# A change to a kernel

A Trainium2 kernel in raw Bass. Each change is traced through the code before it is run; then its result is given, and at the end why.

## The inputs

From the reference program:

~~~python
D_MODEL = 1024
BATCH = 1
SEQ = 256
DEPTH = 1
N_META = 16
EPS = 1e-6
MLA_HEADS = 8
Q_LORA = 384
KV_LORA = 256
QK_NOPE = 64
QK_ROPE = 32
V_DIM = 64
ROPE_BASE = 10000.0
Q_BLOCK = 128
LRU_WIDTH = D_MODEL
LRU_BLOCKS = 8
LRU_BW = LRU_WIDTH // LRU_BLOCKS
CONV_WIDTH = 4
LRU_C = 8.0
N_EXPERTS = 32
TOP_K = 4
D_FF = D_MODEL
SWIGLU_ALPHA = 1.702
SWIGLU_LIMIT = 7.0
EXPERT_BLOCK = 128
OFF_CQ = 0
OFF_CKV = OFF_CQ + Q_LORA
OFF_KR = OFF_CKV + KV_LORA
OFF_RX = OFF_KR + QK_ROPE
OFF_RG = OFF_RX + LRU_WIDTH
OFF_GATE = OFF_RG + LRU_WIDTH
D_IN = OFF_GATE + 2 * D_MODEL
kernel_name = 'hybrid_mla_rglru_moe_meta'
_drawn_inputs = setup_inputs
def setup_inputs(seed: int = 0) -> dict:
    key = jax.random.key(seed)
    ks = jax.random.split(key, 32)
    f32 = jnp.float32
    def nrm(k, shape, scale):
        return jax.random.normal(k, shape, f32) * scale
    def gain(k, shape):
        return 1.0 + 0.01 * jax.random.normal(k, shape, f32)
    L = DEPTH
    a0 = jax.random.uniform(ks[13], (L, LRU_WIDTH), f32, 0.9, 0.999)
    return {
        'x': nrm(ks[0], (BATCH, SEQ, D_MODEL), 1.0),
        'meta_tokens': nrm(ks[1], (N_META, D_MODEL), 1.0),
        'norm_mix_g': gain(ks[2], (L, D_MODEL)),
        'w_in': nrm(ks[3], (L, D_MODEL, D_IN), D_MODEL ** -0.5),
        'b_gate': nrm(ks[4], (L, 2 * D_MODEL), 0.02),
        'q_norm_g': gain(ks[5], (L, Q_LORA)),
        'w_uq': nrm(ks[6], (L, Q_LORA, MLA_HEADS * (QK_NOPE + QK_ROPE)), Q_LORA ** -0.5),
        'kv_norm_g': gain(ks[7], (L, KV_LORA)),
        'w_ukv': nrm(ks[8], (L, KV_LORA, MLA_HEADS * (QK_NOPE + V_DIM)), KV_LORA ** -0.5),
        'w_ao': nrm(ks[9], (L, MLA_HEADS * V_DIM, D_MODEL), (MLA_HEADS * V_DIM) ** -0.5),
        'conv_w': nrm(ks[10], (L, CONV_WIDTH, LRU_WIDTH), CONV_WIDTH ** -0.5),
        'conv_b': nrm(ks[11], (L, LRU_WIDTH), 0.02),
        'w_rg_a': nrm(ks[12], (L, LRU_BLOCKS, LRU_BW, LRU_BW), LRU_BW ** -0.5),
        'b_rg_a': nrm(ks[14], (L, LRU_WIDTH), 0.02),
        'w_rg_x': nrm(ks[15], (L, LRU_BLOCKS, LRU_BW, LRU_BW), LRU_BW ** -0.5),
        'b_rg_x': nrm(ks[16], (L, LRU_WIDTH), 0.02),
        'rg_lambda': jnp.log(a0) - jnp.log1p(-a0),
        'w_ro': nrm(ks[17], (L, LRU_WIDTH, D_MODEL), LRU_WIDTH ** -0.5),
        'w_out': nrm(ks[18], (L, D_MODEL, D_MODEL), D_MODEL ** -0.5),
        'norm_ffn_g': gain(ks[19], (L, D_MODEL)),
        'w_router': nrm(ks[20], (L, D_MODEL, N_EXPERTS), D_MODEL ** -0.5),
        'b_router': nrm(ks[21], (L, N_EXPERTS), 0.01),
        'w_up': nrm(ks[22], (L, N_EXPERTS, D_MODEL, 2 * D_FF), D_MODEL ** -0.5),
        'b_up': nrm(ks[23], (L, N_EXPERTS, 2 * D_FF), 0.02),
        'w_down': nrm(ks[24], (L, N_EXPERTS, D_FF, D_MODEL), D_FF ** -0.5),
        'b_down': nrm(ks[25], (L, N_EXPERTS, D_MODEL), 0.02),
        'norm_final_g': gain(ks[26], (D_MODEL,)),
    }
def setup_inputs(seed=0):
    import zlib
    import numpy as np
    out = dict(_drawn_inputs(seed))
    spreads = {}
    factors = {'b_gate': 3.245,
     'q_norm_g': 4.503,
     'kv_norm_g': 3.686,
     'b_rg_a': 33.802,
     'b_rg_x': 13.977,
     'b_up': 5.218,
     'b_down': 20.99,
     'norm_final_g': 176.431,
     'conv_b': 3.084,
     'norm_ffn_g': 3.097,
     'b_router': 4.33}
    for name, (base, spread) in spreads.items():
        noise = np.random.default_rng([zlib.crc32(name.encode()), seed]).standard_normal(out[name].shape)
        drawn = base * np.exp(spread * noise) if base else spread * noise
        out[name] = __import__('jax').numpy.asarray(drawn.astype(out[name].dtype))
    for name, factor in factors.items():
        out[name] = (out[name] * factor).astype(out[name].dtype)
    return out
~~~

## The kernel

This version passes the check below. Parts that the changes do not touch are left out, as marked.

~~~python
import math
from contextlib import ExitStack
import numpy as np
import concourse.bass as bass
from concourse import mybir
F32 = mybir.dt.float32
I32 = mybir.dt.int32
ALU = mybir.AluOpType
ACT = mybir.ActivationFunctionType
AX_X = mybir.AxisListType.X
P = 128
D = 1024
# ... lines 13 to 23 left out
E = 32
# ... lines 25 to 33 left out
KT = D // P
QT = Q_LORA // P
KVT = KV_LORA // P
# ... lines 37 to 43 left out
SLOTS = 16
SLOT = 2048
CAP = 64
BLOCKS = SEQ // CAP
# ... lines 48 to 51 left out
HALVED = (0, 1, 2, 4, 5, 10, 11)
SECOND_HALVED = (6, 7, 8, 9, 10, 11)
UNITS_E = PER_EXPERT // SPAN
# ... lines 55 to 75 left out
def constants():
# ... lines 77 to 95 left out
    b[:, slice(*CB["slot_id"])] = np.arange(P) % CAP + 1
    n = np.arange(NCOL)
    b[:, slice(*CB["pick"])] = (n[None, :] % E == np.arange(P)[:, None] % E)
    b[:, slice(*CB["block_base"])] = CAP * (n // E)
    return a, b
def mixer_loads():
# ... lines 102 to 107 left out
    for g, kind in enumerate(("gr", "ro")):
# ... lines 109 to 115 left out
LOAD_AT = {(kind, a): n for n, (kind, a, w) in enumerate(LOADS)}
def landings(n):
    return sum(1 for j in range(n % SLOTS, n + 1, SLOTS) if j and LOADS[j][0] != "sum")
MIX_LANDINGS = [landings(M0 - SLOTS + (s - M0) % SLOTS) for s in range(SLOTS)]
def load_width(kind, w):
    return {"in": KT * w, "gr": 4 * w, "ro": 4 * w, "sum": 0, "uq": QT * w, "ukv": KVT * w, "ao": 4 * w, "out": 4 * w, "gates": 4 * P}[kind]
def pack_mixer(g):
    packed = np.zeros((M0, P, SLOT), np.float32)
    for n, (kind, a, w) in enumerate(LOADS):
        if kind == "sum":
            continue
# ... lines 127 to 145 left out
def layer(nc, x_in, xT_in, vec_in, ca_in, cb_in, w_mix, b_gate,
          w_router, b_router, w_exp, b_up, b_down, norm_final_g, out):
    with ExitStack() as ctx:
# ... lines 149 to 152 left out
        ring = sb("ring", [P, SLOTS, SLOT])
# ... lines 154 to 159 left out
        ps = ctx.enter_context(nc.psum_tensor("ps", [P, 8, 512], F32))
        at = [0]
        def view(n, start=None):
            a = at[0] if start is None else start
            if start is None:
# ... lines 165 to 191 left out
        S = view(2 * 2 * KEYS, gel_at + KT * SEQ + 128).rearrange("p (k c t) -> p k c t", k=2, c=2)
# ... lines 193 to 208 left out
        UNIT = SPAN * SLOT
        LATE = SPARE + 4 * UNIT
# ... lines 211 to 213 left out
        seventh = view(SLOT, LATE)
# ... lines 215 to 220 left out
        sel = view(2 * CAP, LATE + 4608).rearrange("p (b t) -> p b t", b=2)
        selm = view(TT * E, LATE + 4608 + CAP).rearrange("p (i e) -> p i e", i=TT)
# ... lines 223 to 225 left out
        actT2 = view(512, LATE + 4736).rearrange("p (j t) -> p j t", j=4)
# ... lines 227 to 241 left out
        w12_22 = view(SLOT, SPARE + UNIT + SLOT).rearrange("p (k n) -> p k n", k=4)
        w21_11 = view(SLOT, SPARE + 2 * UNIT).rearrange("p (k n) -> p k n", k=4)
        w11_22 = view(SLOT, SPARE + 3 * UNIT).rearrange("p (k n) -> p k n", k=4)
# ... lines 245 to 287 left out
        bdn = RING[3][:, SLOT + 1536:2 * SLOT]
# ... lines 289 to 331 left out
        slot_loaded = [sem(f"slot_loaded{s}") for s in range(SLOTS)]
        unit_loaded = [sem(f"unit{r}_loaded") for r in range(2 * UNITS_E)]
# ... lines 334 to 386 left out
        turn2_done, turn2_ready, y2_ready, last_scat = (
            sem(n) for n in ("turn2_done", "turn2_ready", "y2_ready", "last_scat"))
        f_sumsq, f_std, f_rs, gained, fin_dve, fin_act, out_stored = (
            sem(n) for n in ("f_sumsq", "f_std", "f_rs", "gained", "fin_dve", "fin_act", "out_stored"))
# ... lines 391 to 401 left out
        JOB = {job: n for n, job in enumerate(jobs)}
# ... lines 403 to 408 left out
        def _(spe):
            spe.dma_start(vec[:, :], vec_in[:, :]).then_inc(vec_in_s, 16)
            for c in range(4):
                q = SLOT // 4
                spe.dma_start(ring[:, 0, q * c:q * c + q], w_mix[0, :, q * c:q * c + q]).then_inc(head_in[c], 16)
            for n, (kind, a, w) in enumerate(LOADS):
                s = n % SLOTS
                if n == 0:
                    spe.wait_ge(head_in[1], 16)
                    continue
                if kind == "sum":
                    continue
                if n >= SLOTS:
                    spe.wait_ge(weights_used, n - SLOTS + 1)
                used = load_width(kind, w)
                spe.dma_start(ring[:, s, 0:used], w_mix[n, :, 0:used]).then_inc(slot_loaded[s], 16)
                if n == 5:
                    for k in range(TT):
                        spe.dma_start(X[:, k, :], x_in[0, P * k:P * k + P, :]).then_inc(x_in_s, 16)
            def fetch(n, c):
                r = UNITS_E * (n % 2) + c
                spe.dma_start(RING[r], w_exp[n, c // 2, :, UNIT * (c % 2):UNIT * (c % 2) + UNIT]).then_inc(unit_loaded[r], 16)
            def fetch_half(n, c, h):
                r = UNITS_E * (n % 2) + c
                a = UNIT * (c % 2) + SLOT * h
                spe.dma_start(RING[r][:, SLOT * h:SLOT * h + SLOT], w_exp[n, c // 2, :, a:a + SLOT]).then_inc(unit_loaded[r], 16)
            for c in range(6):
                spe.wait_ge(weights_used, M0 - SLOTS + SPAN * (c + 1))
                if c == 3:
                    fetch_half(0, 3, 0)
                    spe.dma_start(RING[3][:, SLOT:SLOT + 1536], w_exp[2, 1, :, UNIT + SLOT:UNIT + SLOT + 1536]).then_inc(ahead_in, 16)
                else:
                    fetch(0, c)
                if c == 2:
                    fetch_half(1, 0, 0)
            fetch_half(1, 5, 1)
            spe.wait_ge(recT_done, 4)
            fetch_half(1, 0, 1)
            fetch_half(1, 1, 0)
            spe.wait_ge(product_done, 1)
            fetch_half(1, 1, 1)
            spe.wait_ge(product_done, 2)
            fetch_half(1, 4, 0)
            spe.wait_ge(product_done, 3)
            fetch_half(1, 5, 0)
            for h in range(4):
                spe.wait_ge(weights_used, M0 - 4 + h + 1)
                fetch_half(1, 2 + h // SPAN, h % SPAN)
            fetch_half(1, 4, 1)
            spe.wait_ge(h_sumsq, TT + 1)
            spe.wait_ge(logT_done, TT)
            spe.dma_start(seventh, w_exp[0, 1, :, UNIT + SLOT:UNIT + 2 * SLOT]).then_inc(seventh_in, 16)
            for n in range(2, 8):
                for c in range(UNITS_E):
                    r = UNITS_E * (n % 2) + c
                    used = M0 + PER_EXPERT * (n - 2) + SPAN * c
                    if n == 2 and c == 3:
                        spe.wait_ge(weights_used, used + 1)
                        fetch_half(n, c, 0)
                        spe.wait_ge(gpickT_done, 1)
                        spe.dma_start(bdn, w_exp[2, 1, :, UNIT + SLOT + 1536:UNIT + 2 * SLOT]).then_inc(ahead_in, 16)
                    elif n < 4 and r in HALVED:
                        for h in range(SPAN):
                            spe.wait_ge(weights_used, used + h + 1)
                            fetch_half(n, c, h)
                    else:
                        spe.wait_ge(weights_used, used + SPAN)
                        fetch(n, c)
            def fetch_pair(it, u, p):
                spe.dma_start(PAIR[3 * (u % 2) + p], w_exp[it * UNROLL + (u + 8), p, :, :])\
                   .then_inc(pair_loaded[3 * (u % 2) + p], 16)
            with spe.Fori(0, PAIRED) as it:
                for u in range(UNROLL):
                    for p in range(3):
                        spe.wait_ge(weights_used, it * (UNROLL * PER_EXPERT) + (M0 + PER_EXPERT * (u + 6) + 4 * (p + 1)))
                        fetch_pair(it, u, p)
            for n, c in [(E - 4, c) for c in range(UNITS_E)] + [(E - 3, c) for c in range(UNITS_E)] \
                    + [(E - 2, c) for c in range(4)] + [(E - 1, c) for c in range(4)]:
                spe.wait_ge(weights_used, M0 + PER_EXPERT * (n - 2) + SPAN * (c + 1))
                fetch(n, c)
            def fetch_part(r, n, t, lo, hi):
                a = SLOT * (t % 2)
                return spe.dma_start(RING[r][:, a + lo:a + hi], w_exp[n, 2, :, SLOT * t + lo:SLOT * t + hi])
            for t in range(4):
                spe.wait_ge(weights_used, M0 + PER_EXPERT * (E - 4) + KT + t + 1)
# ... lines 494 to 504 stand in the diff
                with spe.Fori(0, BLOCKS - 1) as j:
                    with spe.Fori(0, E) as e:
                        spe.wait_ge(weights_used, j * (E * PER_EXPERT) + e * PER_EXPERT + (M0 + E * PER_EXPERT))
                        for c in range(UNITS_E):
                            spe.dma_start(RING[c], w_exp[e, c // 2, :, UNIT * (c % 2):UNIT * (c % 2) + UNIT])\
                               .then_inc(slot_loaded[c], 16)
                spe.wait_ge(more_done, (BLOCKS - 1) * E + 1)
            spe.wait_ge(gather_done, E)
            spe.dma_start(gfin, norm_final_g.rearrange("(a d) -> a d", a=1).broadcast_to([P, D])).then_inc(gfin_in, 16)
            for i, c, ready, count in ((0, 0, fin_dve, 1), (0, 1, fin_dve, 2), (1, 0, fin_dve, 3)):
                spe.wait_ge(ready, count)
                spe.dma_start(out[0, P * i:P * i + P, 512 * c:512 * c + 512], fin[:, i, 512 * c:512 * c + 512])\
                   .then_inc(out_stored, 16)
            spe.wait_ge(out_stored, 16 * 2 * TT)
        @block.tensor
        def _(pe):
            owed = [0]
            def settle(ins):
                if owed[0]:
                    ins.then_inc(weights_used, owed[0])
                    owed[0] = 0
            def slot_of(n):
                return n % SLOTS
            def wait_load(n):
                s = slot_of(n)
                pe.wait_ge(slot_loaded[s], 16 * landings(n))
            def wslot(n, k):
                return ring[:, slot_of(n), :].rearrange("p (k n) -> p k n", k=k)
            load_at = {}
            for n, (kind, a, w) in enumerate(LOADS):
                load_at[(kind, a)] = n
            def begin(job):
                n = JOB[job]
                if n >= 3:
                    pe.wait_ge(proj_read, n - 2)
                return n % 3
            def in_cols(c):
                for (kind, a), n in load_at.items():
                    if kind == "in" and a <= c < a + LOADS[n][2]:
                        return n, c - a, LOADS[n][2]
            def project(job, c, width, lo, hi, part=0, last=False, rows=xnT):
                n, o, w = in_cols(c)
                wait_load(n)
                b = begin(job)
                wv = ring[:, slot_of(n), 0:KT * w].rearrange("p (k n) -> p k n", k=KT)
                for k in range(KT):
                    ins = nc.tensor.matmul(ps[part:part + width, b, 0:hi - lo], wv[:, k, o:o + width],
                                           rows[:, k, lo:hi], start=(k == 0), stop=(k == KT - 1))
                    if k == 0:
                        settle(ins)
                ins.then_inc(proj_done, 1)
                if last:
                    owed[0] += 1
            def keep_clock(bank, n):
                for _ in range(n):
                    nc.tensor.matmul(ps[:, bank, 0:P], ones, ones, start=True, stop=True)
            pe.wait_ge(consts_set, 1)
            keep_clock(0, 10)
            Q = T // 4
            def token_sums(lo, hi):
                for k in range(lo, hi):
                    if k % 2 == 0:
                        pe.wait_ge(xsq_act, k // 2 + 1)
                    for q in range(4):
                        ins = nc.tensor.matmul(ps[32 * q:32 * q + 32, 7, 0:Q], ones[:, 0:32], xsq[:, k, Q * q:Q * q + Q],
                                               start=(k == 0), stop=(k == KT - 1))
                return ins
            wv = wslot(load_at[("in", 0)], KT)
            for k in range(KT):
                if k == 2:
                    token_sums(0, 4)
                if k == 6:
                    token_sums(4, KT).then_inc(xsum_done, 1)
                if k % 2 == 0:
                    pe.wait_ge(head_in[k // 2], 16)
                pe.wait_ge(xw_ready, k + 1)
                for i in range(2):
                    ins = nc.tensor.matmul(ps[:, i, 0:SEQ], wv[:, k, P * i:P * i + P], xw[:, k, N_META:T],
# ... lines 583 to 598 left out
            wv = ring[:, slot_of(n), 0:KT * w].rearrange("p (k n) -> p k n", k=KT)
            for k in range(KT):
                q = ROPE * (k % 4)
                ins = nc.tensor.matmul(ps[q:q + ROPE, b, 0:T], wv[:, k, o:o + ROPE], xnT[:, k, :], start=(k < 4), stop=(k >= 4))
# ... lines 603 to 618 left out
            for t in range(6):
# ... lines 620 to 622 left out
                wv = ring[:, slot_of(n), 0:QT * 384].rearrange("p (k n) -> p k n", k=QT)
                for k in range(QT):
                    ins = nc.tensor.matmul(ps[:, b, 0:SEQ], wv[:, k, P * (t % 3):P * (t % 3) + P], cq[:, k, :],
# ... lines 626 to 634 left out
            wv = wslot(n, KVT)
            for g in range(HEADS // 2):
                b = begin(("k", g))
                for k in range(KVT):
                    for c in range(2):
                        h = 2 * g + c
                        ins = nc.tensor.matmul(ps[NOPE * c:NOPE * c + NOPE, b, 0:T], wv[:, k, P * h:P * h + NOPE],
# ... lines 642 to 654 left out
            for t in range(2):
                b = begin(("v", t))
                for k in range(KVT):
                    ins = nc.tensor.matmul(ps[:, b, :].rearrange("p (h d) -> p h d", h=HEADS),
                                           ckv[:, k, N_META + P * t:N_META + P * t + P],
                                           wv[:, k, :].rearrange("p (h d) -> p h d", h=HEADS)[:, :, NOPE:P],
# ... lines 661 to 663 left out
            for c in range(2):
                for k in range(KVT):
                    for g in range(4):
                        h = 2 * g + c
                        ins = nc.tensor.matmul(ps[32 * g:32 * g + 32, b, VD * c:VD * c + VD],
                                               ckvm[:, k, c, :, :].rearrange("p c j -> p (c j)"),
                                               wv[:, k, P * h + NOPE:P * h + P], start=(k == 0), stop=(k == KVT - 1))
            ins.then_inc(proj_done, 1)
            owed[0] += 1
            def attention_step(s):
# ... lines 674 to 700 left out
                if 1 <= s <= NU:
# ... lines 702 to 705 left out
                    for c in range(2):
                        for j, at in enumerate((N_META, KEYS0 + N_META, KEYS0 + N_META + P)):
# ... lines 708 to 712 left out
            def lru_gates(p):
                n = load_at[("gates", 2 * p)]
                wait_load(n)
                wv = ring[:, slot_of(n), 0:4 * P].rearrange("p (g k n) -> p g k n", g=2, k=2)
                for g, name in ((0, "ra"), (1, "ri")):
                    for k in range(2):
# ... lines 719 to 721 left out
                        ins = nc.tensor.matmul(ps[:, b, 0:T], wv[:, g, k, :], xc[:, k, :], start=True, stop=True)
# ... lines 723 to 755 left out
            for g in range(2):
                n = load_at[("ao", 512 * g)]
                wait_load(n)
                wv = wslot(n, 4)
                for i in range(4):
                    b = branch_begin()
                    for k in range(4):
                        ins = nc.tensor.matmul(ps[:, b, 0:SEQ], wv[:, k, P * i:P * i + P], oT[:, k, :],
# ... lines 764 to 869 left out
            def up_bias(par, lo=0, hi=4):
                for q in range(lo, hi):
                    c, b = q % 2, q // 2
                    nc.tensor.matmul(ps[CAP * c:CAP * c + CAP, b, :], sel[E * q:E * q + E, par, :],
# ... lines 874 to 896 left out
            def scatter(i, rows, turned):
                for c in range(2):
                    ins = nc.tensor.matmul(ps[:, 4 + 2 * i + c, :], turned[CAP * c:CAP * c + CAP, i, :],
                                           rows[CAP * c:CAP * c + CAP, :], start=False, stop=True,
                                           skip_group_check=True)
                return ins
            def up(u, unit_of, at_start, between, own_last=False):
                for k in range(KT):
# ... lines 905 to 911 left out
                    for q in range(4):
                        c, b = q % 2, q // 2
                        ins = nc.tensor.matmul(ps[CAP * c:CAP * c + CAP, b, :], xeT[:, k, CAP * (u % 2):CAP * (u % 2) + CAP],
# ... lines 915 to 923 left out
            def down_step(wd, t, turned, bank):
                wv = wd.rearrange("p (k n) -> p k n", k=2)
                for k in range(2):
                    f = 2 * t + k
                    g, j = f // 4, f % 4
                    for c in range(2):
                        ins = nc.tensor.matmul(ps[CAP * c:CAP * c + CAP, bank, :], turned[:, j, CAP * g:CAP * g + CAP],
                                               wv[:, k, 512 * c:512 * c + 512], start=(f == 0), stop=(f == 7))
                return ins
            def down(n, unit_of):
                for t in range(4):
# ... lines 935 to 938 left out
                    ins = down_step(wd[:, SLOT * (t % 2):SLOT * (t % 2) + SLOT], t, actT, 3)
                    ins.then_inc(weights_used, 1)
            def alone(n):
                landings = 1 if n < 2 else 1 + min(n, 8) // 2 + (n >= E - 2)
                def unit_of(c):
                    r = UNITS_E * (n % 2) + c
                    halves = (n >= 1 and r in SECOND_HALVED) + (n >= 2 and r in HALVED)
                    pe.wait_ge(unit_loaded[r], 16 * (landings + halves))
# ... lines 947 to 1023 left out
            for i in range(TT):
                for c in range(2):
                    nc.tensor.matmul(ps[:, 4 + 2 * i + c, :], gpickT[CAP * c:CAP * c + E, i, :], bdn[CAP * c:CAP * c + E, :],
# ... lines 1027 to 1031 left out
            pe.wait_ge(gpickT_ready, 1)
            pe.wait_ge(act_ready, 1)
            turn_act()
            down(0, alone(0))
            second = alone(1)
            up(1, second, lambda k: None, lambda k: None)
            pe.wait_ge(y_ready, 2)
            pe.wait_ge(gpickT_ready, 1)
            scatter(0, y, gpickT)
            scatter(1, y, gpickT)
            pe.wait_ge(route_ready, 2)
            turn_route(2).then_inc(gpickT_done, 1)
            pe.wait_ge(hidden_read, 2)
            up_bias(0)
            pe.wait_ge(gpickT_ready, 2)
            pe.wait_ge(act_ready, 2)
            turn_act()
            for t in range(4):
                if t < 2:
                    pe.wait_ge(actT_ready, 3 + t)
                if t % SPAN == 0:
                    wd = second(4 + t // SPAN)
                down_step(wd[:, SLOT * (t % 2):SLOT * (t % 2) + SLOT], t, actT, 3).then_inc(weights_used, 1)
                if t == 1:
                    pe.wait_ge(pick_ready, 4)
                    gather(0, 2).then_inc(gather_done, 1)
                if t == 2:
                    pe.wait_ge(xeT_ready, 3)
                    gather(1, 2).then_inc(gather_done, 1)
            for n in range(2, 8, 2):
                even(n, alone(n))
                odd(n + 1, alone(n + 1))
            with pe.Fori(0, PAIRED) as it:
                for u in range(UNROLL):
                    n = it * UNROLL + (u + 8)
                    if u % 2 == 0:
                        even(n, paired(it, u))
                    else:
                        odd(n, paired(it, u))
            even(E - 4, alone(E - 4))
            odd(E - 3, alone(E - 3))
            pe.wait_ge(flag_ready, 1)
            over = pe.value_load(flag_i[0:1, 0:1], min_val=0, max_val=1)
            a, z = E - 2, E - 1
            def last_start(k):
                if k % 4 == 0:
                    pe.wait_ge(xeT_ready, a + (k // 4 + 1))
            up(0, alone(a), last_start, lambda k: None)
            pe.wait_ge(y_ready, a + 1)
            pe.wait_ge(gpickT_ready, a)
            scatter(0, y, gpickT)
            scatter(1, y, gpickT)
            pe.wait_ge(route_ready, a + 1)
            turn_route(2).then_inc(gpickT_done, 1)
            pe.wait_ge(hidden_read, a + 1)
            up_bias(1)
            pe.wait_ge(gpickT_ready, a + 1)
            pe.wait_ge(act_ready, a + 1)
            turn_act()
            up(1, alone(z), lambda k: None, lambda k: None)
            pe.wait_ge(gpickT_ready, a + 1)
            pe.wait_ge(actT_ready, 2 * a + 2)
            def part(r, t):
                return RING[r + t // 2][:, SLOT * (t % 2):SLOT * (t % 2) + SLOT]
            for t in range(2):
                pe.wait_ge(slot_loaded[12 + t], 16 * MIX_LANDINGS[12 + t] + 16)
                ins = down_step(part(4, t), t, actT, 3)
            ins.then_inc(weights_used, SPAN)
            pe.wait_ge(act_ready, z + 1)
            for j in range(4):
                ins = nc.tensor.transpose(ps[:, 2, P * j:P * j + P], hl[:, P * j:P * j + P], ident)
            ins.then_inc(actT_done, 2)
            pe.wait_ge(route_ready, z + 1)
            turn_route(0).then_inc(turn2_done, 1)
            for t in range(2, 4):
                pe.wait_ge(slot_loaded[12 + t], 16 * MIX_LANDINGS[12 + t] + 16)
                ins = down_step(part(4, t), t, actT, 3)
# ... lines 1109 to 1126 stand in the diff
            pe.wait_ge(y2_ready, 1)
            for i in range(TT):
                scatter(i, y2, gpickT2).then_inc(last_scat, 1)
            with pe.If(over > 0):
                with pe.Fori(0, BLOCKS - 1) as j:
                    with pe.Fori(0, E) as e:
                        n = j * E + e + E
                        pe.wait_ge(route_ready, n + 1)
                        up_bias(0)
                        gather(0, 3)
                        gather(1, 2).then_inc(gather_done, 1)
                        pe.wait_ge(xeT_ready, n + 1)
                        turn_route(2).then_inc(gpickT_done, 1)
                        def again(c):
                            pe.wait_ge(slot_loaded[c], j * (16 * E) + e * 16 + (16 * MIX_LANDINGS[c] + 16))
                            return RING[c]
                        up(0, again, lambda k: None, lambda k: None)
                        pe.wait_ge(act_ready, n + 1)
                        turn_act()
                        pe.wait_ge(gpickT_ready, n)
                        down(n, again)
                        pe.wait_ge(y_ready, n + 1)
                        scatter(0, y, gpickT)
                        scatter(1, y, gpickT).then_inc(more_done, 1)
        @block.scalar
        def _(act):
            for c in range(4):
                act.dma_start(xT[:, 2 * c:2 * c + 2, :], xT_in[:, 2 * c:2 * c + 2, :]).then_inc(xT_in_s[c], 16)
            act.wait_ge(consts_set, 1)
            nc.scalar.activation(dummy[:, 0:1], dummy[:, 0:1], ACT.Exp)
            act.wait_ge(softplus_in, 1)
            nc.scalar.activation(sp[:, 0:8], sp[:, 0:8], ACT.Exp, scale=-1.0).then_inc(sp_exp, 1)
            for c in range(4):
                act.wait_ge(xT_in_s[c], 16)
                nc.scalar.activation(xsq[:, 2 * c:2 * c + 2, :], xT[:, 2 * c:2 * c + 2, :], ACT.Square).then_inc(xsq_act, 1)
            act.dma_start(ca[:, P:NCA], ca_in[:, P:]).then_inc(const_in, 16)
            nc.scalar.activation(dummy[:, 1:2], dummy[:, 1:2], ACT.Sqrt)
            act.wait_ge(xsum_done, 1)
            nc.scalar.activation(rx_std, ps[:, 7, 0:T // 4], ACT.Sqrt, bias=epsc, scale=1.0 / D).then_inc(xstd_done, 1)
            def read(job):
                n = JOB[job]
                kind, i = job
                b = n % 3
                act.wait_ge(proj_done, n + 1)
                if kind == "cq":
                    ins = nc.scalar.activation(cq[:, i, :], ps[:, b, 0:SEQ], ACT.Copy)
                elif kind == "ckv":
                    ins = nc.scalar.activation(ckv[:, i, :], ps[:, b, 0:T], ACT.Copy)
                elif kind == "kr":
                    ins = nc.scalar.activation(krope, ps[:, b, 0:T], ACT.Copy)
                elif kind == "rx":
                    if i == 0:
                        act.wait_ge(xs_read, 1)
                    if i >= 2:
                        act.wait_ge(conv_ready, i - 1)
                    ins = nc.scalar.activation(rxp[:, i % 2, CONV - 1:], ps[:, b, 0:T], ACT.Copy)
                elif kind == "q":
                    if i % 3 == 2:
                        ins = nc.scalar.activation(qrope[:, i // 3, :], ps[:, b, 0:SEQ], ACT.Copy)
                    else:
                        h = 4 * (i // 3) + 2 * (i % 3)
                        nc.scalar.activation(qh[0:NOPE, h, :], ps[0:NOPE, b, 0:SEQ], ACT.Copy)
                        ins = nc.scalar.activation(qh[0:NOPE, h + 1, :], ps[NOPE:P, b, 0:SEQ], ACT.Copy)
                elif kind == "k":
                    nc.scalar.activation(kh[0:NOPE, 2 * i, :], ps[0:NOPE, b, 0:T], ACT.Copy)
                    ins = nc.scalar.activation(kh[0:NOPE, 2 * i + 1, :], ps[NOPE:P, b, 0:T], ACT.Copy)
                elif kind == "v":
                    if i < 2:
                        ins = nc.scalar.activation(vtok[:, i, :], ps[:, b, :], ACT.Copy)
                    else:
                        for g in range(4):
                            ins = nc.scalar.activation(vmeta[:, P * g:P * g + P], ps[32 * g:32 * g + 32, b, 0:P], ACT.Copy)
                elif kind == "rg":
                    if i >= 2:
                        act.wait_ge(gelu_free, i // 2)
                    nc.scalar.activation(ug[:, i % 2, :], ps[:, b, 0:SEQ], ACT.Square)
                    ins = nc.scalar.activation(xg[:, i % 2, :], ps[:, b, 0:SEQ], ACT.Copy)
# ... lines 1204 to 1295 left out
            for c in range(2):
                act.dma_start(bdn[CAP * c:CAP * c + E, :], b_down[0, :, 512 * c:512 * c + 512]).then_inc(bdn_in, 16)
# ... lines 1298 to 1340 left out
                    act.wait_ge(actT_done, n * 2 + (h + 1))
                    nc.scalar.activation(turned[:, 2 * h:2 * h + 2, :],
                                         ps[:, banks[h], o[h]:o[h] + 256].rearrange("p (j t) -> p j t", j=2), ACT.Copy)                      .then_inc(actT_ready, 1)
            act.wait_ge(gather_done, 1)
            read_gather(0, 3, 2).then_inc(xeT_ready, 1)
            act.wait_ge(gather_done, 2)
            read_gather(1, 2).then_inc(xeT_ready, 1)
            act.wait_ge(gateT_done, 1)
            read_route(gpickT, 3).then_inc(y_ready, 1)
            def even(n):
                act.wait_ge(glu_ready, n + 1)
                nc.scalar.activation(sg, hg, ACT.Sigmoid, scale=ALPHA).then_inc(sig_done, 1)
                act.wait_ge(gpickT_done, n + 1)
                read_route(gpickT, 2).then_inc(gpickT_ready, 1)
                read_act(n, actT, (3, 2), (0, 0))
                act.wait_ge(weights_used, n * PER_EXPERT + (M0 + PER_EXPERT))
                nc.scalar.activation(y, ps[:, 3, :], ACT.Copy).then_inc(y_ready, 1)
            def odd(n):
                act.wait_ge(gpickT_done, n + 1)
                read_route(gpickT, 2).then_inc(gpickT_ready, 1)
                act.wait_ge(glu_ready, n + 1)
                nc.scalar.activation(sg, hg, ACT.Sigmoid, scale=ALPHA).then_inc(sig_done, 1)
                for h in range(2):
                    act.wait_ge(gather_done, n + (h + 2))
                    read_gather(h, 3 - h).then_inc(xeT_ready, 1)
                read_act(n, actT, (3, 2), (0, 0))
                act.wait_ge(weights_used, n * PER_EXPERT + (M0 + PER_EXPERT))
                nc.scalar.activation(y, ps[:, 3, :], ACT.Copy).then_inc(y_ready, 1)
            even(0)
            act.wait_ge(glu_ready, 2)
            nc.scalar.activation(sg, hg, ACT.Sigmoid, scale=ALPHA).then_inc(sig_done, 1)
            act.wait_ge(gpickT_done, 2)
            read_route(gpickT, 2).then_inc(gpickT_ready, 1)
            read_act(1, actT, (3, 2), (0, 0))
            for h in range(2):
                act.wait_ge(gather_done, 3 + h)
                read_gather(h, 2).then_inc(xeT_ready, 1)
            act.wait_ge(weights_used, M0 + 2 * PER_EXPERT)
            nc.scalar.activation(y, ps[:, 3, :], ACT.Copy).then_inc(y_ready, 1)
            with act.Fori(0, (E - 4) // UNROLL) as it:
                for u in range(0, UNROLL, 2):
                    even(it * UNROLL + (u + 2))
                    odd(it * UNROLL + (u + 3))
            act.wait_ge(flag_ready, 1)
            over = act.value_load(flag_i[0:1, 0:1], min_val=0, max_val=1)
            a, z = E - 2, E - 1
            act.wait_ge(glu_ready, a + 1)
            nc.scalar.activation(sg, hg, ACT.Sigmoid, scale=ALPHA).then_inc(sig_done, 1)
            act.wait_ge(gpickT_done, a + 1)
            read_route(gpickT, 2).then_inc(gpickT_ready, 1)
            read_act(a, actT, (3, 2), (0, 0))
            act.wait_ge(glu_ready, z + 1)
            nc.scalar.activation(sg, hg, ACT.Sigmoid, scale=ALPHA).then_inc(sig_done, 1)
            read_act(z, actT2, (2, 2), (0, 256))
            act.wait_ge(turn2_done, 1)
            read_route(gpickT2, 0).then_inc(turn2_ready, 1)
            act.wait_ge(weights_used, M0 + E * PER_EXPERT - 2 * SPAN)
            nc.scalar.activation(y, ps[:, 3, :], ACT.Copy).then_inc(y_ready, 1)
            with act.If(over > 0):
                with act.Fori(0, BLOCKS - 1) as j:
                    with act.Fori(0, E) as e:
                        n = j * E + e + E
                        act.wait_ge(gather_done, n + 1)
                        for h in range(2):
                            ins = read_gather(h, 3 - h)
                        ins.then_inc(xeT_ready, 1)
                        act.wait_ge(gpickT_done, n)
                        read_route(gpickT, 2).then_inc(gpickT_ready, 1)
                        act.wait_ge(glu_ready, n + 1)
                        nc.scalar.activation(sg, hg, ACT.Sigmoid, scale=ALPHA).then_inc(sig_done, 1)
                        read_act(n, actT, (3, 2), (0, 0))
                        act.wait_ge(weights_used, n * PER_EXPERT + (M0 + PER_EXPERT))
                        nc.scalar.activation(y, ps[:, 3, :], ACT.Copy).then_inc(y_ready, 1)
                act.wait_ge(more_done, (BLOCKS - 1) * E + 1)
            nc.scalar.activation(rs2[:, 0:1], rs2[:, 0:1], ACT.Sqrt)
            act.wait_ge(last_scat, 1)
            nc.scalar.activation(junk.rearrange("p (c n) -> p c n", c=2), ps[:, 4:6, :], ACT.Square,
                                 accum_out=ssf[:, 0:1]).then_inc(f_sumsq, 1)
# ... lines 1419 to 1429 stand in the diff
            act.dma_start(out[0, P:2 * P, 512:1024], fin[:, 1, 512:1024]).then_inc(out_stored, 16)
        @block.vector
        def _(dve):
            chain = [0]
            def link(ins):
                chain[0] += 1
                ins.then_inc(dve_chain, 1)
                dve.wait_ge(dve_chain, chain[0])
            V = nc.vector
            V.memset(dummy, 1.0)
            V.memset(epsc, EPS)
            V.memset(ones, 1.0).then_inc(consts_set, 1)
            link(V.memset(spread, 0.0))
            for q in range(4):
                ins = V.memset(spread[32 * q:32 * q + 1, :], 1.0)
            dve.wait_ge(vec_in_s, 16)
            lam = vec[:, VEC_AT["rg_lambda"]:VEC_AT["rg_lambda"] + 8]
            link(V.tensor_scalar(sp[:, 8:16], lam, -1.0, None, ALU.mult))
            V.tensor_tensor(sp[:, 0:8], sp[:, 8:16], lam, ALU.max).then_inc(softplus_in, 1)
            for k in range(KT):
                if k % 2 == 0:
                    dve.wait_ge(xT_in_s[k // 2], 16)
                V.tensor_scalar(xw[:, k, :], xT[:, k, :], v("norm_mix_g", k), None, ALU.mult).then_inc(xw_ready, 1)
            V.tensor_scalar(hba, vec[:, VEC_AT["b_rg_a"]:VEC_AT["b_rg_a"] + 8], 0.5, None, ALU.mult)
            V.tensor_scalar(hbx, vec[:, VEC_AT["b_rg_x"]:VEC_AT["b_rg_x"] + 8], 0.5, None, ALU.mult)
            V.tensor_scalar(hbg, vec[:, VEC_AT["b_gate"]:VEC_AT["b_gate"] + 16], 0.5, None, ALU.mult)
            dve.wait_ge(xstd_done, 1)
            V.reciprocal(rx_std, rx_std).then_inc(rstd_ready, 1)
            dve.wait_ge(rstd_done, 1)
            dve.wait_ge(xw_ready, KT)
            rstd = ps[:, 3:7, 0:T // 4]
            for k in range(KT):
                V.tensor_tensor(xnT[:, k, :].rearrange("p (q t) -> p q t", q=4),
                                xw[:, k, :].rearrange("p (q t) -> p q t", q=4), rstd, ALU.mult).then_inc(xn_ready, 1)
            ex = eps_x.rearrange("p (q t) -> p q t", q=4)
            V.reciprocal(ex, rstd)
            dve.wait_ge(xn_ready, KT)
            V.memset(rxp[:, :, 0:CONV - 1], 0.0).then_inc(xs_read, 1)
            link(V.memset(ckvm.rearrange("p k v c j -> p (k v c j)"), 0.0))
            dve.wait_ge(proj_read, JOB[("cq", QT - 1)] + 1)
            link(V.tensor_tensor(sqq, cq, cq, ALU.mult))
            link(V.tensor_tensor(sqq[:, 0, :], sqq[:, 0, :], sqq[:, 1, :], ALU.add))
            V.tensor_tensor(sqq[:, 0, :], sqq[:, 0, :], sqq[:, 2, :], ALU.add).then_inc(lora_sq, 1)
            dve.wait_ge(sp_exp, 1)
            link(V.tensor_scalar(sp[:, 16:24], sp[:, 0:8], 2.0, None, ALU.add))
            link(V.reciprocal(sp[:, 16:24], sp[:, 16:24]))
            link(V.tensor_tensor(sp[:, 16:24], sp[:, 0:8], sp[:, 16:24], ALU.mult))
            link(V.tensor_tensor(sp[:, 0:8], sp[:, 16:24], sp[:, 16:24], ALU.mult))
            link(V.tensor_scalar(sp[:, 24:32], sp[:, 0:8], 1.0 / 17, 1.0 / 15, ALU.mult, ALU.add))
            for d in (13, 11, 9, 7, 5, 3, 1):
                link(V.tensor_tensor(sp[:, 24:32], sp[:, 24:32], sp[:, 0:8], ALU.mult))
                link(V.tensor_scalar(sp[:, 24:32], sp[:, 24:32], 1.0 / d, None, ALU.add))
            link(V.tensor_tensor(sp[:, 24:32], sp[:, 24:32], sp[:, 16:24], ALU.mult))
            link(V.tensor_scalar(sp[:, 8:16], sp[:, 8:16], 0.0, None, ALU.max))
            link(V.scalar_tensor_tensor(out=sp[:, 24:32], in0=sp[:, 24:32], scalar=2.0, in1=sp[:, 8:16],
                                        op0=ALU.mult, op1=ALU.add))
            V.tensor_scalar(hc, sp[:, 24:32], -LRU_C / 2, None, ALU.mult)
            V.tensor_scalar(hc2, sp[:, 24:32], -LRU_C, None, ALU.mult)
            V.tensor_scalar(nhc, sp[:, 24:32], LRU_C / 2, None, ALU.mult).then_inc(hc_ready, 1)
            dve.wait_ge(proj_read, JOB[("ckv", KVT - 1)] + 1)
            link(V.tensor_tensor(sqk, ckv, ckv, ALU.mult))
            V.tensor_tensor(sqk[:, 0, :], sqk[:, 0, :], sqk[:, 1, :], ALU.add).then_inc(lora_sq, 1)
            def conv(i):
                k = i % 2
                dve.wait_ge(proj_read, JOB[("rx", i)] + 1)
                if k == 0 and i >= 2:
                    dve.wait_ge(proj_done, JOB[("ri", i - 1)] + 1)
                    dve.wait_ge(lru_arg, i // 2)
                link(V.tensor_scalar(xc[:, k, :], rxp[:, k, 3:3 + T], v("conv_w", 8 * 3 + i), v("conv_b", i),
                                     ALU.mult, ALU.add))
                for w in (2, 1, 0):
                    ins = V.scalar_tensor_tensor(out=xc[:, k, :], in0=rxp[:, k, w:w + T], scalar=v("conv_w", 8 * w + i),
                                                 in1=xc[:, k, :], op0=ALU.mult, op1=ALU.add)
                    if w:
                        link(ins)
                ins.then_inc(conv_ready, 1)
            dve.wait_ge(xs_read, 1)
            link(V.scalar_tensor_tensor(out=eps_x, in0=eps_x, scalar=EPS, in1=eps_x, op0=ALU.mult, op1=ALU.mult))
# ... lines 1508 to 1606 left out
            def loaded(kind, a):
                n = LOAD_AT[(kind, a)]
                dve.wait_ge(slot_loaded[n % SLOTS], 16 * landings(n))
# ... lines 1610 to 1738 left out
            def pick_tokens(n):
                for i in range(TT):
                    for u in range(2):
                        ins = V.tensor_scalar(pick[i][:, u, :], slot_id[:, 0:CAP], posm[:, i, bass.ds(n + u, 1)], rs2[:, i:i + 1],
# ... lines 1743 to 1749 left out
            def select(n, par):
                return V.tensor_scalar(sel[:, par, :], ones[:, 0:CAP], pick_e[:, bass.ds(n, 1)], None, ALU.mult)
# ... lines 1752 to 1762 left out
            def rank_pick(i, bank):
# ... lines 1764 to 1766 left out
                for u in range(2):
                    ins = V.tensor_scalar(pick[i][:, u, :], slot_id[:, 0:CAP], rank[:, i, u:u + 1], rs2[:, i:i + 1],
# ... lines 1769 to 1774 left out
            V.tensor_scalar(sel[:, 0, :], ones[:, 0:CAP], pick_e[:, 0:1], None, ALU.mult)\
# ... lines 1776 to 1842 left out
            link(V.tensor_scalar(cmax[:, 1:2], cmax[:, 0:1], CAP + 0.5, None, ALU.is_gt))
# ... lines 1844 to 1901 left out
            V.tensor_tensor(fin[:, 1, 512:1024], ps[:, 7, :], gfin[:, 512:1024], ALU.mult).then_inc(gained, 1)
# ... lines 1903 to 1915 left out
def kernel(**inputs):
# ... lines 1917 to 1926 left out
    units = np.concatenate([up.reshape(E, KT // SPAN, P, SPAN * SLOT), down.reshape(E, 4 // SPAN, P, SPAN * SLOT)],
                           axis=1).reshape(E * UNITS_E, P, SPAN * SLOT)
    arrays["w_exp"] = np.ascontiguousarray(
        units.reshape(E, 3, 2, P, SPAN * SLOT).transpose(0, 1, 3, 2, 4)).reshape(E, 3, P, 2 * SPAN * SLOT)
# ... lines 1931 to 1940 left out
~~~

## The check

Each version is built for the chip and then run in the instruction-level simulator with its race detector on. The run must end, and the outputs must be finite and agree with the reference within bounds. A version can fail by a data race, a semaphore race, a deadlock, NaN or inf, wrong values, a read of memory that it has not written, or a refusal by the build. The simulator fills memory that was never written with NaN and refuses most reads of bytes that still belong to an earlier tile.

## Change 1, to the kernel above

~~~diff
--- before.py
+++ after.py
@@ -494,11 +494,11 @@
                 fetch_part(4 + t // 2, E - 2, t, 0, SLOT).then_inc(slot_loaded[12 + t], 16)
             for t in range(4):
                 spe.wait_ge(weights_used, M0 + PER_EXPERT * (E - 3) + KT + t + 1)
-                if t < 3:
-                    fetch_part(10 + t // 2, E - 1, t, 0, SLOT).then_inc(slot_loaded[8 + t], 16)
+                if t < 2:
+                    fetch_part(10, E - 1, t, 0, SLOT).then_inc(slot_loaded[8 + t], 16)
                 else:
-                    fetch_part(11, E - 1, t, 0, SLOT // 2).then_inc(slot_loaded[11], 16)
-                    fetch_part(11, E - 1, t, SLOT // 2, SLOT).then_inc(slot_loaded[7], 16)
+                    fetch_part(11, E - 1, t, 0, SLOT // 2).then_inc(slot_loaded[8 + t], 16)
+                    fetch_part(11, E - 1, t, SLOT // 2, SLOT).then_inc(slot_loaded[4 + t], 16)
             spe.wait_ge(flag_ready, 1)
             over = spe.value_load(flag_i[0:1, 0:1], min_val=0, max_val=1)
             with spe.If(over > 0):
@@ -1109,18 +1109,18 @@
             ins.then_inc(weights_used, SPAN)
             pe.wait_ge(hidden_read, z + 1)
             pe.wait_ge(actT_ready, 2 * z + 2)
-            for t in range(3):
+            for t in range(2):
                 pe.wait_ge(slot_loaded[8 + t], 16 * MIX_LANDINGS[8 + t] + 16)
                 down_step(part(10, t), t, actT2, 1)
                 if t == 0:
                     pe.wait_ge(y_ready, z + 1)
                     scatter(0, y, gpickT)
-            wv = part(10, 3).rearrange("p (k n) -> p k n", k=2)
-            for k, s in ((0, 11), (1, 7)):
+            for t, k, s in ((2, 0, 10), (2, 1, 6), (3, 0, 11), (3, 1, 7)):
+                wv = part(10, t).rearrange("p (k n) -> p k n", k=2)
                 pe.wait_ge(slot_loaded[s], 16 * MIX_LANDINGS[s] + 16)
                 for c in range(2):
-                    ins = nc.tensor.matmul(ps[CAP * c:CAP * c + CAP, 1, :], actT2[:, 2 + k, CAP:2 * CAP],
-                                           wv[:, k, 512 * c:512 * c + 512], start=False, stop=(k == 1))
+                    ins = nc.tensor.matmul(ps[CAP * c:CAP * c + CAP, 1, :], actT2[:, 2 * (t - 2) + k, CAP:2 * CAP],
+                                           wv[:, k, 512 * c:512 * c + 512], start=False, stop=(t == 3 and k == 1))
             ins.then_inc(weights_used, 2 * SPAN)
             scatter(1, y, gpickT)
             pe.wait_ge(turn2_ready, 1)
@@ -1419,11 +1419,11 @@
             act.wait_ge(f_sumsq, 1)
             nc.scalar.activation(rsf[:, 0:1], ssf[:, 0:1], ACT.Sqrt, bias=epsc, scale=1.0 / D).then_inc(f_std, 1)
             act.wait_ge(last_scat, TT)
-            act.wait_ge(gained, 1)
             nc.scalar.activation(junk.rearrange("p (c n) -> p c n", c=2), ps[:, 6:8, :], ACT.Square,
                                  accum_out=ssf[:, 1:2]).then_inc(f_sumsq, 1)
             act.wait_ge(f_sumsq, 2)
             nc.scalar.activation(rsf[:, 1:2], ssf[:, 1:2], ACT.Sqrt, bias=epsc, scale=1.0 / D).then_inc(f_std, 1)
+            act.wait_ge(gained, 1)
             act.wait_ge(f_rs, 2)
             nc.scalar.activation(fin[:, 1, 512:1024], fin[:, 1, 512:1024], ACT.Copy, scale=rsf[:, 1:2]).then_inc(fin_act, 1)
             act.wait_ge(fin_act, 1)
~~~

### Trace

1. The diff, hunk by hunk.
   - Load queue: tail loads of expert E-1. Parts t=0,1 stay whole on `slot_loaded[8]` and `[9]`. Part t=2 becomes two half loads on `slot_loaded[10]` and `[6]`. Part t=3 keeps its halves on `[11]` and `[7]`. Memory: `RING[10]`, `RING[11]`.
   - Tensor queue: `down_step` now runs for t=0,1. The four remaining (t, k) pairs are inlined, writing PSUM bank 1 from `actT2` and `part(10, t)`.
   - Scalar queue: `act.wait_ge(gained, 1)` moves from before the second Square, which reads `ps[:, 6:8, :]`, to just before the `f_rs` wait.

2. Addresses of the loads. `fetch_part` uses `a = SLOT * (t % 2)`.
   - t=0 fills `RING[10][:, 0:2048]` and t=1 fills `RING[10][:, 2048:4096]`.
   - t=2 fills `RING[11][:, 0:1024]` and then `[1024:2048]`. t=3 fills `RING[11][:, 2048:3072]` and `[3072:4096]`.
   - The reader takes `RING[r + t // 2]` with r=10, so t=2 gives RING[11] at 0 and t=3 gives RING[11] at 2048.
   - The source columns `SLOT * t + lo` span 4096 to 8192 for t=2,3, inside the row of 2·SPAN·SLOT = 8192.
   
   Every byte that was loaded before is still loaded, once.

3. Do the half loads match the k halves? `rearrange("p (k n) -> p k n", k=2)` on 2048 columns puts k=0 at columns 0..1023 and k=1 at 1024..2047. The pairs (2,0,10), (2,1,6), (3,0,11), (3,1,7) wait on the semaphore that the load side gives each half: `8 + t` is 10 and 11, `4 + t` is 6 and 7. Each matmul reads only the half whose load it has awaited.

4. The stationary operand. `down_step` uses f = 2t+k, g = f//4, j = f%4. For t=2, k=0: f=4, g=1, j=0. For t=2, k=1: j=1. For t=3: j=2 and 3. The new index `2 * (t - 2) + k` gives 0, 1, 2, 3 with columns `CAP:2 * CAP`, which is g=1. The products are the same. The start flag was set at f=0 inside `down_step` for t=0, and `start=False` holds for the rest. `stop` falls on (3,1) only, which is f=7. The values match the old sum.

5. Semaphore 6: can its wait be met by other increments? The target is `16 * MIX_LANDINGS[6] + 16`, and `MIX_LANDINGS` counts the earlier loads that increment that slot. The range for s=6 is `landings(M0 - SLOTS + (s - M0) % SLOTS)`, the last load in slot 6, so the target is one load beyond. The overflow branch increments `slot_loaded[c]` for c below `UNITS_E`. An expert has KT + 4 = 12 weight uses, by the ring arithmetic (`KT + t + 1` for t up to 3), and SPAN is 2, so UNITS_E is 6 and c is 0..5. Slot 6 is outside it. The load is issued after a wait on `weights_used` deep in the experts, long past the mixer uses. No mix-up arises from the printed lines.

6. Could the ring be overwritten early, or the tensor queue stall? The t=2 halves follow the same wait, `M0 + PER_EXPERT * (E - 3) + KT + t + 1`, that the whole part followed, so expert E-3 is done with that memory. The order of loads in the queue is t=0,1,2a,2b,3a,3b and the tensor queue consumes in that order. The final `ins.then_inc(weights_used, 2 * SPAN)` sits on the last matmul as before. No cycle forms.

7. The moved wait, on the consumer side. `fin[:, 1, 512:1024]` is produced by the Vector line `V.tensor_tensor(fin[:, 1, 512:1024], ps[:, 7, :], gfin[:, 512:1024], ALU.mult).then_inc(gained, 1)`. The Scalar line that scales `fin[:, 1, 512:1024]` still comes after `act.wait_ge(gained, 1)`. The SBUF dependency stays closed.

8. The moved wait, on the PSUM side. The second Square reads `ps[:, 6:8, :]`, banks 6 and 7, all 128 partitions. The Vector line above reads bank 7, all 128 partitions. What orders the two now?
   - Before the change, `wait_ge(gained, 1)` held the Square until the Vector read of bank 7 was complete.
   - After it, the Scalar queue before the Square has waited on `last_scat` at TT, on `f_sumsq` at 1 by its own increment, and on earlier values. `last_scat` comes from the tensor queue's `scatter(i, y2, gpickT2).then_inc(last_scat, 1)`, which says nothing of the Vector read: that read needs the finished bank 7 and therefore follows the same last scatter.

9. Could the order run the other way, with the Vector read waiting for the Square? The Square increments `f_sumsq` to 2. If the Vector instruction waited for 2, the earlier kernel would have hung, since its Square waited for `gained`. That version passes and the Vector queue is unchanged by the diff, so no such wait exists. The lines before 1902 are left out, but this argument does not need them. The one remaining path, through `f_rs`, is awaited by the Scalar queue only after the Square.

10. Does read against read matter? The Trainium skill's PSUM page says any two of TensorE, ScalarE and VectorE on one bank and quadrant at once raise `PSUM_COLLISION`, a ScalarE read with a VectorE read included, and that the readers mostly get wrong data. Both instructions cover all four quadrants of bank 7. Both become ready after the second `last_scat` increment, so overlap is likely: the Square streams 1024 columns, half of them in bank 7, and the Vector multiply streams 512.

11. Weighing. The load and matmul hunks close on addresses, indices and counts. The moved wait leaves two engines on bank 7 with nothing ordering them, on every schedule. The check names a PSUM bank conflict among data races. The doubt left is whether the detector reports two reads; the hardware rule counts them. The forecast is a failure by an unordered PSUM bank access between the second Square and the Vector multiply.

Verdict before the run: it fails with a data race (chance of passing: 17 in 100).

### Result

The version failed with a data race.

~~~text
PsumBankConflict: PSUM bank conflict (core 0): Activation READ(ps) and the earlier DVE READ(ps) both use PSUM bank 7, partitions 0-31, and nothing orders them: the earlier instruction is DVE instruction #613 and engine Activation is only synchronized with DVE instructions through #612.
Prior Instruction I-4511 : DVE TensorTensor wait:S[last_scat]>=2 out=[dt.float32@ring_set+17920:[[32768, 128], [1, 512]]] in=[dt.float32@ps_set+3584:[[4096, 128], [1, 512]], dt.float32@work_set+18976:[[22944, 128], [1, 512]]] op=AluOpType.mult  update:S[gained]++1
Current Instruction I-3481 : ACT Activation wait:S[last_scat]>=2 out=[dt.float32@ring_set+20480:[[32768, 128], [1, 1024]], dt.float32@small_set+152:[[160, 128], [1, 1]]] in=[dt.float32@ps_set+3072:[[4096, 128], [1, 1024]], 0, 1, 0] func=ActivationFunctionType.Square  update:S[f_sumsq]++1
~~~

## Trying a fix

Steps 8 and 10 found this fault: DVE instruction #613 is the multiply into `fin[:, 1, 512:1024]`, the Activation READ is the second Square, both wait for `last_scat` at 2, and Activation knows DVE only through #612. The wait on `gained` has to stand before that Square again.

~~~diff
--- before.py
+++ after.py
@@ -1420,9 +1420,9 @@
             nc.scalar.activation(rsf[:, 0:1], ssf[:, 0:1], ACT.Sqrt, bias=epsc, scale=1.0 / D).then_inc(f_std, 1)
             act.wait_ge(last_scat, TT)
+            act.wait_ge(gained, 1)
             nc.scalar.activation(junk.rearrange("p (c n) -> p c n", c=2), ps[:, 6:8, :], ACT.Square,
                                  accum_out=ssf[:, 1:2]).then_inc(f_sumsq, 1)
             act.wait_ge(f_sumsq, 2)
             nc.scalar.activation(rsf[:, 1:2], ssf[:, 1:2], ACT.Sqrt, bias=epsc, scale=1.0 / D).then_inc(f_std, 1)
-            act.wait_ge(gained, 1)
             act.wait_ge(f_rs, 2)
             nc.scalar.activation(fin[:, 1, 512:1024], fin[:, 1, 512:1024], ACT.Copy, scale=rsf[:, 1:2]).then_inc(fin_act, 1)
~~~

With `gained` awaited before the Square, the Vector read of bank 7 is complete when the Scalar read starts, and the later scaling of `fin` stays ordered behind it. The wait order is that of the passing kernel, so no new cycle arises. The risk left is in the split loads, which the first fault may have hidden: the counts of `slot_loaded[6]` and `slot_loaded[10]`, which by the trace's steps 2 to 6 hold. Chance of passing: 91 in 100.

The patched version passed the check.

The patched version was not run on a chip. The patch cures the fault by ordering the two reads. It takes back the moved wait, and with it any overlap of the second Square with the Vector multiply, and keeps the load split. The patched version therefore differs from the first kernel only in the split, so its pass tests the split alone.

## Why change 1 failed

Under the rule on the Trainium skill's PSUM page, two engines must not access one bank and quadrant at the same time, reads against reads included. Before the change, the wait on `gained` ahead of the second Square kept these two reads apart. A run of the failing version on a chip would be open to `PSUM_COLLISION` if the reads overlap there; whether they do was not measured.

The trace in hindsight. One sentence of step 11 is false: the check as printed does not name a PSUM bank conflict among data races. Its list has "a data race" and does not mention PSUM banks, and it is the result that shows the bank conflict counted as one. Steps 8 to 10 decided the case and hold: step 8 found that `last_scat` says nothing of the Vector read, step 9 ruled out an order the other way by the passing kernel's own wait, and step 10 applied the bank rule to two reads.

Step 8 inferred the multiply's wait, which is not among the printed lines, from its need for the finished bank 7, and the message confirms it as `S[last_scat]>=2`. The result settles the doubt in step 11: the detector does report two reads. The overlap called likely in step 10 was not measured. Steps 2 to 6 cleared the load split, and the patched version, which keeps it, passed.

To carry over. When a semaphore wait is moved later past a PSUM read or write, list every bank that the access touches and check that any other engine's access to the same bank and quadrant, even a read, is still ordered with it. The wait may have guarded the bank as well as the buffer its producer writes.
